# A change to a kernel

A Trainium2 kernel in Tile. Each change is traced through the code before it is run; then its result is given, and at the end why.

## The inputs

From the reference program:

~~~python
D_MODEL = 1024
BATCH = 1
SEQ = 1024
DEPTH = 1
N_META = 16
D_MIX = D_MODEL
EPS = 1e-6
DIFF_HEADS = 4
DIFF_QK_DIM = 64
DIFF_V_DIM = 2 * DIFF_QK_DIM
DIFF_WIDTH = DIFF_HEADS * DIFF_V_DIM
ATTN_BLOCK = 128
REL_BUCKETS = 32
REL_MAX_DIST = 128
HGRN_HEADS = 4
HGRN_EXPAND = 128
HGRN_WIDTH = D_MIX - DIFF_WIDTH
HGRN_HEAD_V = HGRN_WIDTH // HGRN_HEADS
HGRN_KDIM = HGRN_HEADS * HGRN_EXPAND
HGRN_CHUNK = 16
COL_SIZES = [DIFF_HEADS * 2 * DIFF_QK_DIM,
             DIFF_HEADS * 2 * DIFF_QK_DIM,
             DIFF_WIDTH,
             HGRN_KDIM,
             HGRN_KDIM,
             HGRN_WIDTH,
             HGRN_WIDTH]
IN_COLS = sum(COL_SIZES)
SPLITS = [int(s) for s in np.cumsum(COL_SIZES)[:-1]]
D_FF = 2816
CONV_WIDTH = 3
kernel_name = "hymba_diffattn_hgrn2_convffn_layer"
_drawn_inputs = setup_inputs
def setup_inputs(seed: int = 0) -> dict:
    key = jax.random.key(seed)
    ks = jax.random.split(key, 17)
    f32 = jnp.float32
    def nrm(k, shape, s):
        return jax.random.normal(k, shape, f32) * s
    def gain(k, shape):
        return 1.0 + 0.02 * jax.random.normal(k, shape, f32)
    return {
        "x": nrm(ks[0], (BATCH, SEQ, D_MODEL), 1.0),
        "meta_tokens": nrm(ks[1], (N_META, D_MODEL), 1.0),
        "rel_bias_table": nrm(ks[2], (REL_BUCKETS, DIFF_HEADS), 0.5),
        "hgrn_lb_logits": nrm(ks[3], (DEPTH + 1, HGRN_KDIM), 0.1),
        "ln_mix_pre": gain(ks[4], (DEPTH, D_MODEL)),
        "ln_mix_post": gain(ks[5], (DEPTH, D_MODEL)),
        "w_in": nrm(ks[6], (DEPTH, D_MODEL, IN_COLS), D_MODEL ** -0.5),
        "diff_lambda": nrm(ks[7], (DEPTH, 4, DIFF_QK_DIM), 0.1),
        "diff_subln": gain(ks[8], (DEPTH, DIFF_V_DIM)),
        "hgrn_gnorm": gain(ks[9], (DEPTH, HGRN_HEAD_V)),
        "w_out": nrm(ks[10], (DEPTH, D_MIX, D_MODEL), D_MIX ** -0.5),
        "ln_ffn_pre": gain(ks[11], (DEPTH, D_MODEL)),
        "ln_ffn_post": gain(ks[12], (DEPTH, D_MODEL)),
        "w_ffn_up": nrm(ks[13], (DEPTH, D_MODEL, 2 * D_FF), D_MODEL ** -0.5),
        "ffn_conv_w": nrm(ks[14], (DEPTH, CONV_WIDTH, 2 * D_FF), CONV_WIDTH ** -0.5),
        "ffn_conv_b": nrm(ks[15], (DEPTH, 2 * D_FF), 0.01),
        "w_ffn_down": nrm(ks[16], (DEPTH, D_FF, D_MODEL), D_FF ** -0.5),
    }
def setup_inputs(seed=0):
    import zlib
    import numpy as np
    out = dict(_drawn_inputs(seed))
    spreads = {}
    factors = {'ln_mix_post': 3.299,
     'diff_subln': 4.154,
     'hgrn_gnorm': 5.17,
     'ln_ffn_pre': 3.39,
     'ln_ffn_post': 4.999,
     'ffn_conv_b': 6.939}
    for name, (base, spread) in spreads.items():
        noise = np.random.default_rng([zlib.crc32(name.encode()), seed]).standard_normal(out[name].shape)
        drawn = base * np.exp(spread * noise) if base else spread * noise
        out[name] = __import__('jax').numpy.asarray(drawn.astype(out[name].dtype))
    for name, factor in factors.items():
        out[name] = (out[name] * factor).astype(out[name].dtype)
    return out
~~~

## The kernel

This version passes the check below. Parts that the changes do not touch are left out, as marked.

~~~python
import math
from contextlib import ExitStack, nullcontext
import concourse.bass as bass
import concourse.tile as tile
from concourse import mybir
from concourse._compat import with_exitstack
from concourse.masks import make_identity
F32 = mybir.dt.float32
F32R = mybir.dt.float32r
U8 = mybir.dt.uint8
AF = mybir.ActivationFunctionType
ALU = mybir.AluOpType
AX = mybir.AxisListType
PSUM = bass.MemoryType.PSUM
P = 128
META = 16
SEQ = 1024
L = META + SEQ
D = 1024
KD = D // P
DFF = 2816
NF = DFF // P
HEADS = 4
NBLK = 9
# ... lines 25 to 42 stand in the diff
    def __getattr__(self, name):
        call = getattr(self.engine, name)
        def issue(*args, **kw):
            ins = call(*args, **kw)
            return self.tc.keep_in_program_order(ins) if self.state["ordered"] else ins
        return issue
def interleave(dense, sides, fill, lead=0):
    sides = list(sides)
    live = True
    def feed(budget):
        nonlocal live
        while live and budget > 0:
            c = next(dense, False)
            if c is False:
                live = False
            elif c is None:
                return
            else:
                budget -= c
    feed(lead)
    while sides:
        for s in list(sides):
            c = next(s, False)
            if c is False:
                sides.remove(s)
                continue
            feed(fill * (c or 1))
    feed(1e12)
@with_exitstack
def layer_kernel(ctx: ExitStack, tc: tile.TileContext, x, meta, xt, relative, lbl, gpre, gpost, win,
# ... lines 73 to 75 left out
    V, A = Ordered(tc, nc.vector, state), Ordered(tc, nc.scalar, state)
    G = Ordered(tc, nc.gpsimd, state)
    T, SY = nc.tensor, nc.sync
    def pool(name, bufs, side="left", space=None):
        kw = {"side": side} if space is None else {"space": space}
# ... lines 81 to 85 left out
    A.preload_act_table_set("natural_log_exp_and_others")
    ctx.enter_context(tc.manual_schedule(engines={mybir.EngineType.PE}))
    c_cm, cp = pool("const", 1)
# ... lines 89 to 95 stand in the diff
    make_identity(nc, ident)
    eps = const([P, 1], "eps")
    G.memset(eps, EPS)
    one = const([P, 1], "one")
    G.memset(one, 1.0)
    lb = const([P, HEADS], "lb")
    omlb = const([P, HEADS], "omlb")
    nomlb = const([P, HEADS], "nomlb")
# ... lines 104 to 109 left out
    G.memset(m0.bitcast(F32), 0.0)
    m0_7 = const([P, 2, 1, 2], "m0_7", F32R)
    hsc = dp.tile([SEQ, D], F32, tag="hsc", name="hsc")
    gsc = dp.tile([DFF, SEQ], F32, tag="gsc", name="gsc")
    tsc = dp.tile([4, DFF // 2, 512], F32, tag="tsc", name="tsc")
# ... lines 115 to 123 stand in the diff
        A.copy(hi, raw)
        with nullcontext() if after is None else tc.issue_after(after.ins):
            low = (eng or G).tensor_tensor(lo, raw, hi.bitcast(F32), op=ALU.subtract)
        if eng in (None, G):
            lows.append(low)
        return low
    def load_split(src, name, where=None, bufs=4):
        raw = wp.tile([P, 512], F32, tag="wr", name=f"wr_{name}", bufs=WR)
        hi = (where or wp).tile([P, 512], F32R, tag="wh", name=f"wh_{name}", bufs=bufs)
        lo = (where or wp).tile([P, 512], F32R, tag="wl", name=f"wl_{name}", bufs=bufs)
        last_load.append(SY.dma_start(raw, src))
        split(hi, lo, raw)
        return hi, lo
    def rstd_of(dst, ss, n):
        A.activation(dst, ss, AF.Ln, bias=eps[: dst.shape[0]], scale=1.0 / n)
        return A.activation(dst, dst, AF.Exp, scale=-0.5)
    mx_cm, mxp = pool("mix", 1)
    MIX = {"X0": 2064, "X1": 2176, "X2": 2080}
    def mix_tile(tag, dt, name):
        return mxp.tile([P, MIX[tag]], dt, tag=tag, name=name)
    def gap(where, name, n):
        where.tile([P, n // 4], F32, tag=name, name=name, bufs=1)
    def long_tile(name):
        return mix_tile("X0", F32, name)
    def parts_tile(name):
        return mxp.tile([P, 2, 384], F32R, tag="ms", name=f"ms{name}", bufs=2)
    def parts_store(k, b0, b1, m, off):
        n = b1 - b0
        for l in range(2):
# ... lines 153 to 160 stand in the diff
            kk = k + NF // 2 * r
            return wdown[P * kk: P * (kk + 1), 512 * c: 512 * (c + 1)]
        def add(j, k, src):
            with tc.issue_after(lows[-1].ins):
                G.dma_start(tsc[j][P * k: P * (k + 1)], src, accum_op=ALU.add, max_dma_last_dim=512)
        def copies(k):
            for j, r, c in ((0, 0, 1), (2, 1, 1), (1, 1, 1), (3, 1, 0)):
                with tc.issue_after(last_load[-1].ins):
# ... lines 169 to 172 left out
        stages = ((0, copies), (1, firsts), (2, lambda k: add(1, k, tsc[0][P * k: P * (k + 1)])),
                  (3, lambda k: add(3, k, tsc[1][P * k: P * (k + 1)])))
# ... lines 175 to 177 left out
                if rest == 0 and 0 <= k < NF // 2:
                    do(k)
            yield
# ... lines 181 to 208 stand in the diff
    xr = []
# ... lines 210 to 226 stand in the diff
        blks = range(*GROUPS[g])
        ss = zp.tile([P, 3], F32, tag="ss", name=f"ss{g}", bufs=3)
        if g == 0:
            V.memset(ss, 1.0)
        for c, i in sorted(enumerate(blks), key=lambda b: b[1] == 0):
            r = rows(i)
            if i in on_vector:
                V.tensor_tensor(x_rows[i][:r], x_rows[i][:r], x_rows[i][:r], op=ALU.mult)
                V.reduce_sum(ss[:r, c:c + 1], x_rows[i][:r], axis=AX.X)
            else:
                A.activation(x_rows[i][:r], x_rows[i][:r], AF.Square, accum_out=ss[:r, c:c + 1])
        rstd_of(ss, ss, D)
        res = {}
        for c, i in enumerate(blks):
            r = rows(i)
            res[i] = zp.tile([P, P], F32, tag="dg", name=f"dg{i}", bufs=3)
            if i in (1, 2, 3, 6):
                A.mul(res[i], ident, ss[:, c:c + 1])
            else:
                V.tensor_scalar(res[i][:r, :r], ident[:r, :r], ss[:r, c:c + 1], None, ALU.mult)
        return res
    def x_spread(g, stats):
        pt = ps_m(f"prs{g}")
        o = 0
        for i in range(*GROUPS[g]):
            r = rows(i)
            T.matmul(pt[:, o:o + r], ones[:r], stats[i][:r, :r], start=True, stop=True)
            o += r
        return pt[:, :o]
# ... lines 256 to 264 stand in the diff
        SY.dma_start(sub8, subln)
        V.tensor_scalar(sub8, sub8, 0.8, None, ALU.mult)
        SY.dma_start(gn, gnorm)
        SY.dma_start(cwt, cw)
        SY.dma_start(cbt, cb)
        lmx = zp.tile([P, HEADS], F32, tag="lmx", name="lmx", bufs=1)
# ... lines 271 to 300 left out
        pt = ps_m(f"pb{h}")
# ... lines 302 to 307 left out
    def to_nat(dst, srcT, b0, b1, name):
        pt = ps_m(f"pn_{name}")
        j0 = max(b0, 1)
        off = start(j0) - start(b0)
# ... lines 312 to 319 left out
    def sigmoid(dst, e, src):
        A.activation(e, src, AF.Exp, scale=-1.0)
        V.tensor_scalar(e, e, BIG, None, ALU.min)
        A.activation(e, e, AF.Ln, bias=one)
        A.activation(dst, e, AF.Exp, scale=-1.0)
    late = []
    carry = []
    halved = [None]
    ends = {}
    def carried():
# ... lines 330 to 341 stand in the diff
        def ev_f(g, b0, b1, t0, t1, pt):
            fs = t["f"][:, t0:t1]
            sigmoid(fs, t["kr"][:, t0:t1], pt)
            A.activation(t["kr"][:, t0:t1], fs, AF.Identity, bias=omlb[:, h:h + 1], scale=nomlb[:, h:h + 1])
            A.activation(fs, fs, AF.Identity, bias=lb[:, h:h + 1], scale=omlb[:, h:h + 1])
        def ev_q(g, b0, b1, t0, t1, pt):
            A.mul(t["q"][:, t0:t1], pt, 128 ** -0.5)
        def ev_i(g, b0, b1, t0, t1, pt):
            ht = hp.tile([P, 384], F32, tag="ht", name=f"ht{h}_{g}", bufs=3)
            A.copy(ht[:, : t1 - t0], pt)
            late.append((t["vn"], ht, b0, b1, f"vh{h}_{g}"))
# ... lines 353 to 362 stand in the diff
    def hgrn_head(t, done=None):
        h, f, kr, vn = t["h"], t["f"], t["kr"], t["vn"]
        big = range(1, NBLK)
# ... lines 366 to 372 stand in the diff
            pr = src.rearrange("p (b two) -> p b two", two=2)
            halved[0] = G.tensor_tensor(dst, pr[:, :, 0], pr[:, :, 1], op=ALU.mult)
        halve(f, t1)
        halve(t1, t2)
        def diag():
            pt = ps_m(f"pd{h}")
# ... lines 379 to 387 left out
        def level(lev):
# ... lines 389 to 415 left out
            if lev == 2:
                off = 0
                for src, w in ((t2, 130), (None, 65), (None, 32), (None, 16), (None, 8)):
                    src = tree[-1] if w != 32 else tree[-1][:, 1:]
# ... lines 420 to 435 left out
            else:
                for g in range(4):
                    gs = slice(32 * g, 32 * g + 32)
                    ends["a"] = A.copy(am[gs, :8, gs], a32[gs])
        diag()
        yield 3
        for lev in range(1, 8):
            level(lev)
# ... lines 444 to 450 stand in the diff
            pt = ps_m(f"pk{nm}")
            nn = 3 if b1 < NBLK else 2
            for c in range(nn):
                T.transpose(pt[:, c * P:(c + 1) * P], kr[:, start(b0 + c):start(b0 + c) + P], ident)
            A.copy(kn[:, :nn], pt[:, : nn * P].rearrange("p (n c) -> p n c", c=P))
            yield
            pu = ps_m(f"pu{nm}")
# ... lines 458 to 474 left out
            on, ss = norm_tiles(nm)
            for c in range(3):
                A.activation(on[:, c], po[:, c * P:(c + 1) * P], AF.Square, accum_out=ss[:, c:c + 1])
            t0, t9 = start(b0), start(b1 - 1) + P
            tail = normed(4 + h, b0, po[:, : 3 * P].rearrange("p (n c) -> p n c", n=3), on, ss, P, 3, gn, nm, q(t0, t9), t["gate"][:, t0:t9])
            next(tail)
            yield
            if b1 == NBLK and done is None:
                carry.append(tail)
                return
# ... lines 485 to 490 stand in the diff
                if 0 <= step - g:
                    next(chains[g], None)
            yield 2.5
# ... lines 494 to 496 left out
    def norm_tiles(nm):
        return (hp.tile([P, 3, P], F32, tag="on", name=f"on{nm}", bufs=2),
                hp.tile([P, 8], F32, tag="nss", name=f"nss{nm}", bufs=2))
    def normed(k, b0, src, on, ss, C, n, gain, nm, raw=None, gate=None):
# ... lines 501 to 508 left out
        pt = ps_m(f"ss{nm}")
        W = start(b0 + n - 1) + rows(b0 + n - 1) - start(b0)
# ... lines 511 to 513 left out
        if gate is None:
            raw = on.rearrange("p n c -> p (n c)")[:, :W]
# ... lines 516 to 521 left out
        if b0 == 0:
            hl = [m0_7[:, l, 0] if k == KD - 1 else m0[:, 32 * l + 2 * k:32 * l + 2 * k + 2] for l in range(2)]
            halves(hl[0], hl[1], slice(META - 2, META))
        first = max(b0, 1)
# ... lines 526 to 535 left out
    def attn_in(h):
        qs = [ap_.tile([P, L], F32R, tag=f"q{m}", name=f"q{m}_{h}") for m in range(2)]
        ks = [ap_.tile([P, L], F32R, tag=f"k{m}", name=f"k{m}_{h}") for m in range(2)]
        vn = ap_.tile([P, NBLK, P], F32, tag="avn", name=f"avn{h}")
        G.memset(vn[:, 0], 0.0)
        rr = ap_.tile([P, 256], F32, tag="rr", name=f"rr{h}")
        own = [slice(0, 64), slice(64, 128)]
        oth = [slice(64, 128), slice(0, 64)]
        def ev_q(g, b0, b1, t0, t1, pt):
            for m in range(2):
                A.mul(qs[m][own[m], t0:t1], pt[own[m]], 0.125)
            for m in range(2):
                V.scalar_tensor_tensor(qs[m][oth[m], t0:t1], pt[own[m]], 0.125, qs[m][own[m], t0:t1].bitcast(F32), ALU.mult, ALU.subtract)
        def ev_k(g, b0, b1, t0, t1, pt):
            for m in range(2):
                A.copy(ks[m][own[m], t0:t1], pt[own[m]])
            for m in range(2):
                V.tensor_tensor(kl[m][own[m], t0:t1], pt[own[m]], ks[m][own[m], t0:t1].bitcast(F32), op=ALU.subtract)
            for m in range(2):
                A.copy(ks[m][oth[m], t0:t1], ks[m][own[m], t0:t1].bitcast(F32))
        def ev_v(g, b0, b1, t0, t1, pt):
# ... lines 557 to 563 stand in the diff
        pend = {}
        def scores(i):
            r = rows(i)
            q0 = start(i)
            W = q0 + r
            nm = f"{h}_{i}"
            pb = ap_.tile([P, 2, L], F32, tag="pb", name=f"pb{nm}", bufs=2)
# ... lines 571 to 617 left out
        def values(i):
            r = rows(i)
            q0 = start(i)
            W = q0 + r
            nm = f"{h}_{i}"
            pb = pend.pop(i)
            pieces = [list(range(j, min(j + 4, i + 1))) for j in range(0, i + 1, 4)]
            ats = []
            for pi, blks in enumerate(pieces):
# ... lines 627 to 635 left out
                lo = 1 if pi == 0 else 0
# ... lines 637 to 641 left out
        def apply(i):
            r = rows(i)
            q0 = start(i)
            W = q0 + r
# ... lines 646 to 656 left out
            on, ss, i0 = pend["on"]
# ... lines 658 to 671 left out
        for i in range(NBLK):
            if i + 2 < NBLK:
                ahead = scores(i + 2)
                yield next(ahead)
            yield from apply(i)
            if i + 2 < NBLK:
                yield from ahead
            if i + 2 == NBLK:
                yield 2
# ... lines 681 to 707 stand in the diff
    def load_raw(j, c):
        if j == 2:
            raws[j, c] = zp.tile([P, 512], F32, tag=f"wv{c}", name=f"wv{c}", bufs=1)
        else:
            raws[j, c] = wp.tile([P, 512], F32, tag="wr", name=f"wr_{tiles[j][1]}_{c}", bufs=WR)
        SY.dma_start(raws[j, c], win[tiles[j][0]][:, 512 * c: 512 * (c + 1)])
    for i in (1, 0, 2):
        load_x(i)
    open_xt(1)
    load_raw(0, 0)
    load_xt(0, 0, 4)
    SY.dma_start(gcol, gpre)
    load_raw(1, 0)
# ... lines 721 to 729 stand in the diff
    for c in range(2):
        for j in range(3):
            if j < 2:
                parts[j][c] = tuple(wp.tile([P, 512], F32R, tag=t, name=f"{t}_{tiles[j][1]}_{c}", bufs=4) for t in ("wh", "wl"))
            else:
                parts[j][c] = third[c][:, 0], third[c][:, 1]
    def w_hi(j, c, eng):
        (eng.copy if eng is A else eng.tensor_copy)(parts[j][c][0], raws[j, c])
# ... lines 738 to 758 stand in the diff
            T.matmul(pt[:, :P], ones, ones, start=True, stop=True)
    warm = ps_m("warm")
    keep_busy(warm, WARM)
    stats = x_stats(0, (0,))
    spread = {0: x_spread(0, stats)}
    keep_busy(warm, 4)
    w_hi(0, 0, G)
    w_lo(0, 0, G)
# ... lines 767 to 777 left out
    for k in range(4):
        x_lo(0, k, V)
    for c in range(2):
        w_lo(2, c, V)
    for k in range(4, KD):
        x_lo(0, k, V)
    for m in range(2):
        G.memset(az[m], 0.0)
# ... lines 786 to 814 stand in the diff
        x_norm(1, k, spread[1])
        x_hi(1, k)
    for k in range(KD):
        x_lo(1, k, G)
# ... lines 819 to 870 stand in the diff
    ident32 = hp.tile([P, 32], F32, tag="ident32", name="ident32")
    V.tensor_reduce(ident32, ident.rearrange("p (g j) -> p j g", g=4), axis=AX.X, op=ALU.add)
    am = hp.tile([P, NBLK, P], F32, tag="am", name="am")
# ... lines 874 to 883 stand in the diff
    wo_cm, wop = pool("wo", 7)
    ml_cm, mlp = pool("mixload", 1)
    y_cm, yp = pool("y0", 1)
    y0 = yp.tile([P, NBLK, 512], F32, tag="y0", name="y0")
    ssy = yp.tile([P, NBLK, 4], F32, tag="ssy", name="ssy")
    gpo0 = yp.tile([P, 512], F32, tag="gpo0", name="gpo0")
    wo_low = {}
    def load_wo(n):
        res = []
        for k in range(KD):
            raw = wp.tile([P, 512], F32, tag="wr", name=f"wor{n}_{k}", bufs=WR)
            last_load.append(SY.dma_start(raw, wout[P * k: P * (k + 1), 512 * n: 512 * (n + 1)]))
            if n == 0 and k < 2:
                hi = wp.tile([P, 512], F32R, tag="wh", name=f"woh{n}_{k}", bufs=4)
                lo = wp.tile([P, 512], F32R, tag="wl", name=f"wol{n}_{k}", bufs=4)
            elif k < 5 if n == 0 else k > 5:
                hi, lo = (wsp.tile([P, 512], F32R, tag="wd", name=f"wo{x}{n}_{k}") for x in "hl")
            else:
                hi = wop.tile([P, 512], F32R, tag="woh", name=f"woh{n}_{k}")
                lo = wop.tile([P, 512], F32R, tag="wol", name=f"wol{n}_{k}")
# ... lines 904 to 912 left out
    def out_part(m, py, wo, ks, first, last):
        r = m.shape[-1]
        for k in ks:
            hi, lo = wo[k]
# ... lines 917 to 923 left out
    def meta_part(py, wo, full):
        for k in range(KD - 1):
            hi, lo = wo[k]
# ... lines 927 to 960 left out
        py = ps_b(f"pz{p}")
        m = m0_7 if p == 0 else k7(p)
        for _ in out_part(m, py, wo0[KD - 1:], range(1), True, True):
# ... lines 964 to 970 left out
    def out_first():
# ... lines 972 to 974 left out
        for i, c in steps:
# ... lines 976 to 984 left out
            if i == 4 and c == 2:
                py = ps_in("py0_0")
                yield from meta_part(py, wo0, False)
                part = ap_.tile([P, L], F32, tag="q0", name="part")[:2, :512]
# ... lines 989 to 993 left out
    p_cm, pp = pool("ps3", 8, space=PSUM)
    def ps_b(name):
        return pp.tile([P, 512], F32, tag="b", name=name)
# ... lines 997 to 1006 left out
    raws, sums, made, marks = {}, {}, {}, {}
    def load_raw4(ft):
        raws.clear()
        for nm, m, c in (("11", ft, 0), ("22", ft + NF, 1), ("21", ft + NF, 0), ("12", ft, 1)):
# ... lines 1011 to 1014 left out
        sums[nm] = wp.tile([P, 512], F32, tag="wr", name=f"ws{nm}", bufs=WR)
        G.tensor_tensor(sums[nm], a, b, op=op)
# ... lines 1017 to 1037 left out
        where = swp if q % 2 else wp
        hi = where.tile([P, 512], F32R, tag="wh", name=f"uh{q}", bufs=4)
        lo = where.tile([P, 512], F32R, tag="wl", name=f"ul{q}", bufs=4)
        split(hi, lo, src, G if j % 2 == 0 and j and (ft > 1 or j != 4) else V, marks.get((ft - 1, 0)) if j == 1 else None)
        made[q] = (hi, lo)
    plain = {}
    def prep_plain():
        load_raw4(0)
        for j, nm in enumerate(("11", "12", "21", "22")):
            where = swp if j % 2 else wp
            hi = where.tile([P, 512], F32R, tag="wh", name=f"uh{nm}", bufs=4)
            lo = where.tile([P, 512], F32R, tag="wl", name=f"ul{nm}", bufs=4)
# ... lines 1050 to 1072 left out
    def post(i, py, free=None):
        r, t0 = tok(i)
# ... lines 1075 to 1080 left out
            a2 = bp.tile([P, D], F32, tag="a2", name=f"a2_{i}", bufs=1)
        tmp = qp.tile([P, 512], F32, tag="tmp", name=f"tmp{i}", bufs=1)
# ... lines 1083 to 1086 left out
        A.activation(s1, s1, AF.Ln, bias=ssy[:r, i, 0:1], scale=1.0 / D)
        A.activation(s1, s1, AF.Exp, scale=-0.5)
# ... lines 1089 to 1103 left out
        r, t0 = tok(i)
        a2 = a2t.pop(i)
        cs = slice(t0 - 14, t0 - 14 + r)
        for half in range(2):
# ... lines 1108 to 1120 left out
        tag, n, off = (tag + (8 * WN[p], 0)[len(tag) - 1:])[:3]
# ... lines 1122 to 1124 left out
        hi, lo = t_tiles(p, j, where, tag)
# ... lines 1126 to 1133 left out
        b11, b12, b21, b22 = (quarter(p, j) for j in (0, 7, 4, 6))
# ... lines 1135 to 1137 left out
        V.tensor_tensor(b12, b22, b12, op=ALU.subtract)
        V.tensor_tensor(b22, b22, b11, op=ALU.subtract)
# ... lines 1140 to 1145 left out
        V.tensor_tensor(b21, b21, b22, op=ALU.subtract)
# ... lines 1147 to 1150 left out
        for _ in out_part(*args):
# ... lines 1152 to 1155 left out
        py = ps_b(f"py1_{i}")
# ... lines 1157 to 1245 left out
        nm = f"{ft}_{p}"
# ... lines 1247 to 1249 left out
        pair = mxp.tile([P, 768], F32, tag="ms", name=f"xu_{nm}", bufs=2)
        x1, u2 = pair[:, :n], pair[:, WN[0]:WN[0] + n]
        u3 = xup.tile([P, WN[0]], F32, tag="u3", name=f"u3_{nm}")[:, :n]
        def mm(j, pt, first):
            hi, lo = made[7 * ft + j]
            th, tl = tt[p][j]
            for k in range(4):
                s = slice(P * k, P * (k + 1))
                T.matmul(pt, hi[:, s], th[:, k], start=(first and k == 0), stop=False, skip_group_check=True)
                T.matmul(pt, hi[:, s], tl[:, k], start=False, stop=False, skip_group_check=True)
                T.matmul(pt, lo[:, s], th[:, k], start=False, stop=(k == 3), skip_group_check=True)
        pa = bank(f"pa{nm}")[:, :n]
# ... lines 1262 to 1264 left out
        pb = bank(f"pb{nm}")[:, :n]
        mm(1, pb, True)
        marks[ft, p] = marks["last"] = V.tensor_tensor(u2, pb, x1, op=ALU.add)
        yield
        pc = bank(f"pc{nm}")[:, :n]
# ... lines 1270 to 1272 left out
        V.tensor_tensor(u3, pb, x1, op=ALU.add)
        marks["last"] = V.tensor_tensor(uu[:, n:2 * n], pc, u3, op=ALU.add)
# ... lines 1275 to 1279 left out
        marks["last"] = V.tensor_tensor(uu[:, :n], pb, x1, op=ALU.add)
        yield
        mm(6, pc, False)
        marks["last"] = V.tensor_tensor(ug[:, n:2 * n], pc, u2, op=ALU.add)
# ... lines 1284 to 1294 left out
    for _ in range(3):
# ... lines 1296 to 1314 left out
    for _ in p0:
        pass
    for _ in p1:
# ... lines 1318 to 1320 left out
    NH = NF // 2
    LOOK = 3
    ORDER = (1, 2, 5, 6, 3, 7, 4)
    keep, ready = {}, {}
# ... lines 1325 to 1359 left out
        nm = f"{pr}_{k}"
# ... lines 1361 to 1363 left out
        wh = wp.tile([P, 512], F32R, tag="wh", name=f"wh{nm}", bufs=4)
        wl = wp.tile([P, 512], F32R, tag="wl", name=f"wl{nm}", bufs=4)
# ... lines 1366 to 1394 left out
    x1 = ep.tile([P, 4, 512], F32, tag="e0", name="x1")
    u2 = ep.tile([P, 4, 512], F32, tag="e1", name="u2")
# ... lines 1397 to 1412 left out
    def mms(i, m, cs=slice(0, 512)):
        pr, k = steps[i]
        gh, gl, wh, wl = ready[i]
        s = slice(P * m, P * (m + 1))
        py, wh, wl = banks[pr][m][:, cs], wh[:, cs], wl[:, cs]
# ... lines 1418 to 1422 left out
        sq = wp.tile([P, 512], F32, tag="wr", name=f"sq{m}_{c}", bufs=WR)
        A.activation(sq, src, AF.Square, accum_out=ssd[:, m, c:c + 1])
    def rstd(m, c):
        s_ = ssd[:, m, c:c + 1]
        A.activation(s_, s_, AF.Ln, bias=ssd[:, m, 1 - c:2 - c], scale=1.0 / D)
        A.activation(s_, s_, AF.Exp, scale=-0.5)
# ... lines 1429 to 1431 left out
        A.activation(s_, s_, AF.Identity, bias=eps, scale=1.0 / D)
    def evac(pr, m, py):
        if pr == 1:
            A.copy(x1[:, m], py)
        elif pr == 2:
            V.tensor_tensor(c11[:, m], py, x1[:, m], op=ALU.add)
            squares(c11[:, m], m, 0)
            as_bias(m, 0)
            G.tensor_tensor(c11[:, m], c11[:, m], gfo[:, :512], op=ALU.mult)
        elif pr == 5:
            A.copy(x5[:, m], py)
        elif pr == 6:
            V.tensor_tensor(u2[:, m], py, x1[:, m], op=ALU.subtract)
        elif pr == 3:
            c = u2[:, m]
            V.tensor_tensor(c, c, py, op=ALU.subtract)
            squares(c, m, 1)
            s_ = rstd(m, 1)
            hh = fp.tile([P, D], F32, tag="hh", name=f"hh{m}", bufs=2)
            SY.dma_start(hh, hsc[P * m: P * (m + 1), :])
            V.scalar_tensor_tensor(hh[:, :512], c11[:, m], s_, hh[:, :512], ALU.mult, ALU.add)
            G.tensor_tensor(c, c, gfo[:, 512:], op=ALU.mult)
            V.scalar_tensor_tensor(hh[:, 512:], c, s_, hh[:, 512:], ALU.mult, ALU.add)
            SY.dma_start(out[P * m: P * (m + 1), :], hh)
        elif pr == 7:
            V.tensor_tensor(x1[:, m], py, x1[:, m], op=ALU.subtract)
            c = x5[:, m]
            V.tensor_tensor(c, x1[:, m], c, op=ALU.subtract)
            squares(c, 4 + m, 1)
            as_bias(4 + m, 1)
            G.tensor_tensor(c, c, gfo[:, 512:], op=ALU.mult)
        else:
            c = x1[:, m]
            V.tensor_tensor(c, py, c, op=ALU.subtract)
            squares(c, 4 + m, 0)
            V.tensor_tensor(c, c, gfo[:, :512], op=ALU.mult)
            s_ = rstd(4 + m, 0)
            hh = hhs[m]
            V.scalar_tensor_tensor(hh[:, :512], c, s_, hh[:, :512], ALU.mult, ALU.add)
            A.mul(x5[:, m], x5[:, m], s_)
            G.tensor_tensor(hh[:, 512:], hh[:, 512:], x5[:, m], op=ALU.add)
            SY.dma_start(out[P * (4 + m): P * (5 + m), :], hh)
    def last_rows():
        parts = slice(0, 256), slice(256, 512)
        part = ssd[:, 0, 0:1]
        s_ = ssd[:, 7, 0:1]
        for q, cs in enumerate(parts):
# ... lines 1479 to 1482 left out
            sq = wp.tile([P, 512], F32, tag="wr", name=f"sq7_{2 + q}", bufs=WR)
# ... lines 1484 to 1493 left out
        for cs in parts:
# ... lines 1495 to 1561 left out
def kernel(**inputs):
# ... lines 1563 to 1567 left out
    feed, args = {}, []
    for name in _NAMES:
        a = arrays[name]
        feed[f"in_{name}_dram"] = a
        args.append(nc.dram_tensor(f"in_{name}_dram", a.shape, mybir.dt.from_np(a.dtype), kind="ExternalInput").ap())
    args.append(nc.dram_tensor("out_0_dram", (SEQ, D), F32, kind="ExternalOutput").ap())
# ... lines 1574 to 1577 left out
~~~

## The check

Each version is built for the chip and then run in the instruction-level simulator with its race detector on. The run must end, and the outputs must be finite and agree with the reference within bounds. A version can fail by a data race, a semaphore race, a deadlock, NaN or inf, wrong values, a read of memory that it has not written, or a refusal by the build. The simulator fills memory that was never written with NaN and refuses most reads of bytes that still belong to an earlier tile. Tile gives a tile its slot at its first write; tiles of one tag take their slots in the order in which the code first writes them, while other ready work may be reordered; a deadlock over slots is found when the kernel is built.

## Change 1, to the kernel above

~~~diff
--- before.py
+++ after.py
@@ -25,18 +25,19 @@
 EPS = 1e-6
 BIG = 9.0e18
 NEG = -3.0e38
-GROUPS = [(0, 3), (3, 6), (6, 9)]
+GROUPS = [(0, 3), (3, 5), (5, 7), (7, 9)]
+CHAINS = [(0, 3), (3, 6), (6, 9)]
+HW = 256
 WN = [258, 256]
 C0 = [0, 514]
 FA, FH, FO = 840, 800, 740
 WR = 4
 WARM = 26
+FLUSH = 10
 def start(i):
     return 0 if i == 0 else META + P * (i - 1)
 def rows(i):
     return META if i == 0 else P
-def place(t):
-    return t + (0 if t < start(3) else 16)
 class Ordered:
     def __init__(self, tc, engine, state):
         self.tc, self.engine, self.state = tc, engine, state
@@ -89,7 +90,7 @@
     w_cm, wp = pool("weights", 1, "right")
     d_cm, dp = pool("scratch", 1, space=bass.MemoryType.DRAM)
     p_cm, pp = pool("ps0", 1, space=PSUM)
-    deep = {"ip": 3, "m": 5}
+    banks_of = {"ip": ("ip", 3), "m": ("m", 5)}
     def const(shape, name, dt=F32):
         return cp.tile(shape, dt, tag=name, name=name)
     ident = const([P, P], "ident")
@@ -115,9 +116,11 @@
     msc = dp.tile([NBLK, P, 2, KD * P], F32, tag="msc", name="msc")
     rsc = dp.tile([HEADS, P * 384], F32, tag="rsc", name="rsc")
     def ps_in(name):
-        return pp.tile([P, 512], F32, tag="ip", name=name, bufs=deep["ip"])
+        tag, n = banks_of["ip"]
+        return pp.tile([P, 512], F32, tag=tag, name=name, bufs=n)
     def ps_m(name):
-        return pp.tile([P, 512], F32, tag="m", name=name, bufs=deep["m"])
+        tag, n = banks_of["m"]
+        return pp.tile([P, 512], F32, tag=tag, name=name, bufs=n)
     def ps_s(name):
         return pp.tile([P, 2, 512], F32, tag="S", name=name)
     def split(hi, lo, raw, eng=None, after=None):
@@ -153,8 +156,15 @@
             SY.dma_start(msc[b0:b1, :, l, P * k:P * k + P].rearrange("b p c -> p b c"),
                          m[:, l, off:off + P * n].bitcast(F32).rearrange("p (b c) -> p b c", c=P))
     at_cm, atp = pool("at", 1)
-    gap(atp, "edge", 64)
-    ahi, alo = (atp.tile([P, KD, P * NBLK], F32R, tag=t, name=t) for t in ("ahi", "alo"))
+    gap(atp, "edge", 320)
+    def halves_tile(tag, shape):
+        return [atp.tile([P] + shape, F32R, tag=f"{tag}{x}", name=f"{tag}{x}") for x in "hl"]
+    left = halves_tile("g0", [KD, META + 2 * P]), halves_tile("g1", [KD, HW])
+    op = {nm: halves_tile(nm, [KD // 2, HW]) for nm in ("b11", "b21", "b22", "b12")}
+    def act(l, k, g):
+        if g < 2:
+            return left[g][l][:, k]
+        return op[f"b{1 + k // 4}{g - 1}"][l][:, k % 4]
     last_load, lows = [], []
     def down_sums():
         def quarter_of(k, r, c):
@@ -181,28 +191,115 @@
     wd_sums = down_sums()
     at_p_cm, ap_ = pool("attn", 1, "right")
     z_cm, zp = pool("pre", 2, "right")
-    def load_m(m, name, where=None, bufs=4):
-        return [load_split(win[m][:, 512 * c: 512 * (c + 1)], f"{name}_{c}", where, bufs) for c in range(2)]
-    def proj_group(g, parts, name, evac):
+    def span(g):
         b0, b1 = GROUPS[g]
-        t0, t1 = start(b0), start(b1 - 1) + P
-        n = t1 - t0
-        pt = ps_in(f"pi_{name}_{g}")
+        return start(b0), start(b1 - 1) + P
+    feed = {"load": iter(()), "split": iter(())}
+    raw_of, part_of = {}, {}
+    def load_next():
+        key = next(feed["load"], None)
+        if key is not None:
+            m, c = key
+            raw_of[key] = wp.tile([P, 512], F32, tag="wr", name=f"wr_{m}_{c}", bufs=WR)
+            last_load.append(SY.dma_start(raw_of[key], win[m][:, 512 * c: 512 * (c + 1)]))
+    def slot(name):
+        return tuple(wp.tile([P, 512], F32R, tag=t, name=f"{t}_{name}", bufs=4) for t in ("wh", "wl"))
+    def split_next():
+        entry = next(feed["split"], None)
+        if entry is not None:
+            key, keep = entry
+            part_of[key] = slot(f"{key[0]}_{key[1]}")
+            split(*part_of[key], raw_of[key])
+            if not keep:
+                del raw_of[key]
+                load_next()
+    def feed_of(items):
+        keys = [((m, c), len(ms) == 2) for ms, *_ in items for m in ms for c in range(2)]
+        feed.update(load=iter([k for k, _ in keys]), split=iter(keys))
+    def step(pt, w, a, first, last):
+        cost = max(115.0, 0.42 * pt.shape[-1])
+        for n, (x, y) in enumerate(((0, 0), (0, 1), (1, 0))):
+            T.matmul(pt, w[x], a[y], start=(first and n == 0), stop=(last and n == 2), skip_group_check=True)
+            yield cost
+    def plain(pt, ws, g, half=lambda: None):
         for k in range(KD):
-            yield from proj_step(pt[:, :n], parts, k, t0, t1, lambda: evac(g, b0, b1, t0, t1, pt[:, :n]))
-    def proj_step(pt, parts, k, t0, t1, evac):
-        cost = max(115.0, 0.42 * (t1 - t0))
-        hi, lo = parts[k // 4]
-        s = slice(P * (k % 4), P * (k % 4 + 1))
-        ts = slice(place(t0), place(t0) + t1 - t0)
-        T.matmul(pt, hi[:, s], ahi[:, k, ts], start=(k == 0), stop=False)
-        yield cost
-        T.matmul(pt, hi[:, s], alo[:, k, ts], start=False, stop=False)
-        yield cost
-        T.matmul(pt, lo[:, s], ahi[:, k, ts], start=False, stop=(k == KD - 1))
-        if k == KD - 1:
-            evac()
-        yield cost
+            w = [x[:, P * (k % 4): P * (k % 4 + 1)] for x in ws[k // 4]]
+            yield from step(pt, w, [act(l, k, g) for l in range(2)], k == 0, k == KD - 1)
+            if k == 3:
+                half()
+    def product(pt, w, a, first, last):
+        for k in range(4):
+            yield from step(pt, [x[:, P * k: P * (k + 1)] for x in w], [y[:, k] for y in a], first and k == 0, last and k == 3)
+    def bank(name, n=HW):
+        return ps_in(f"pi_{name}")[:, :n]
+    def left_chunk(g, ws, name, evac, half=lambda: None):
+        t0, t1 = span(g)
+        pt = bank(f"{name}_{g}", t1 - t0)
+        yield from plain(pt, ws, g, half)
+        evac(g, *GROUPS[g], t0, t1, pt)
+    def two(ms, names, evacs):
+        (mA, mB), (nA, nB), (eA, eB) = ms, names, evacs
+        a1, a2 = (part_of.pop((mA, c)) for c in range(2))
+        b1, b2 = (part_of.pop((mB, c)) for c in range(2))
+        r11, r12, r21, r22 = (raw_of.pop((m, c)) for m in ms for c in range(2))
+        G.tensor_tensor(r22, r21, r22, op=ALU.add)
+        G.tensor_tensor(r21, r11, r21, op=ALU.subtract)
+        G.tensor_tensor(r11, r22, r11, op=ALU.subtract)
+        G.tensor_tensor(r12, r12, r11, op=ALU.subtract)
+        sums = {}
+        def prepare(j, raw):
+            sums[j] = slot(f"s{j}_{mA}")
+            split(*sums[j], raw, V)
+            load_next()
+        x1, u2, w5 = (tmp[:, HW * n: HW * (n + 1)] for n in range(3))
+        yield from left_chunk(0, (a1, a2), nA, eA)
+        pa = bank(f"{nA}_a")
+        yield from product(pa, a1, op["b11"], True, True)
+        A.copy(x1, pa)
+        yield from left_chunk(1, (a1, a2), nA, eA, lambda: prepare(2, r11))
+        yield from product(pa, a2, op["b21"], False, True)
+        eA(2, 5, 7, *span(2), pa)
+        prepare(1, r22)
+        yield from left_chunk(0, (b1, b2), nB, eB)
+        pb = bank(f"{nB}_b")
+        yield from product(pb, sums[2], op["t2"], True, True)
+        V.tensor_tensor(u2, pb, x1, op=ALU.add)
+        prepare(3, r21)
+        pc = bank(f"{nB}_c")
+        yield from product(pc, sums[1], op["t1"], True, True)
+        V.tensor_tensor(w5, pc, u2, op=ALU.add)
+        prepare(4, r12)
+        yield from left_chunk(1, (b1, b2), nB, eB, split_next)
+        pd = bank(f"{nB}_d")
+        yield from product(pd, sums[3], op["t3"], True, True)
+        V.tensor_tensor(w5, pd, w5, op=ALU.add)
+        split_next()
+        yield from product(pc, sums[4], op["b22"], False, True)
+        V.tensor_tensor(x1, pc, u2, op=ALU.add)
+        eA(3, 7, 9, *span(3), x1)
+        split_next()
+        yield from product(pd, b2, op["t4"], False, True)
+        V.tensor_tensor(u2, pd, u2, op=ALU.add)
+        eB(2, 5, 9, span(2)[0], L, tmp[:, HW:])
+        split_next()
+    def one_tile(ms, names, evacs):
+        (m,), (name,), (evac,) = ms, names, evacs
+        w1, w2 = ws = [part_of.pop((m, c)) for c in range(2)]
+        x1 = tmp[:, :HW]
+        yield from left_chunk(0, ws, name, evac)
+        pa = bank(f"{name}_a")
+        yield from product(pa, w1, op["b11"], True, True)
+        A.copy(x1, pa)
+        yield from left_chunk(1, ws, name, evac)
+        yield from product(pa, w2, op["b21"], False, True)
+        evac(2, 5, 7, *span(2), pa)
+        pb = bank(f"{name}_b")
+        yield from product(pb, w1, op["t1"], True, False)
+        yield from product(pb, w2, op["b22"], False, True)
+        V.tensor_tensor(x1, pb, x1, op=ALU.add)
+        evac(3, 7, 9, *span(3), x1)
+        split_next()
+        split_next()
     gcol = zp.tile([P, KD], F32, tag="gcol", name="gcol", bufs=1)
     ones = zp.tile([P, P], F32, tag="ones", name="ones", bufs=1)
     G.memset(ones, 1.0)
@@ -210,17 +307,11 @@
     def open_xt(g):
         b0, b1 = GROUPS[g]
         w = KD * (start(b1 - 1) + P - start(b0))
-        raw = mix_tile("X1", F32, "xr0") if g == 0 else zp.tile([P, w], F32, tag=f"xr{g}", name=f"xr{g}", bufs=1)
+        raw = mix_tile("X1", F32, "xr0") if g == 0 else zp.tile([P, KD * HW], F32, tag=f"xr{g}", name=f"xr{g}", bufs=1)
         xr.append(raw[:, :w].rearrange("p (k t) -> p k t", k=KD))
-    def span(g):
-        b0, b1 = GROUPS[g]
-        return start(b0), start(b1 - 1) + P
     def load_xt(g, k0, k1):
         t0, t1 = span(g)
         SY.dma_start(xr[g][:, k0:k1], xt[:, KD * t0 + (t1 - t0) * k0:KD * t0 + (t1 - t0) * k1].rearrange("p (k t) -> p k t", k=k1 - k0))
-    def cols(g):
-        t0, t1 = span(g)
-        return slice(place(t0), place(t0) + t1 - t0)
     def load_x(i):
         SY.dma_start(x_rows[i][: rows(i)], meta if i == 0 else x[P * (i - 1): P * i, :])
     def x_stats(g, on_vector=()):
@@ -256,9 +347,9 @@
     def x_norm(g, k, pt):
         return V.scalar_tensor_tensor(xr[g][:, k], xr[g][:, k], gcol[:, k:k + 1], pt, ALU.mult, ALU.mult)
     def x_hi(g, k):
-        return A.copy(ahi[:, k, cols(g)], xr[g][:, k])
+        return A.copy(act(0, k, g), xr[g][:, k])
     def x_lo(g, k, eng):
-        return eng.tensor_tensor(alo[:, k, cols(g)], xr[g][:, k], ahi[:, k, cols(g)].bitcast(F32), op=ALU.subtract)
+        return eng.tensor_tensor(act(1, k, g), xr[g][:, k], act(0, k, g).bitcast(F32), op=ALU.subtract)
     def smalls():
         lg = zp.tile([P, 2, HEADS], F32, tag="lg", name="lg", bufs=1)
         SY.dma_start(lg, lbl)
@@ -330,12 +421,16 @@
         tails = list(carry)
         carry.clear()
         return tails
+    def hgrn_tiles(h):
+        return [((16 + h, 12 + h),), ((20 + h, 24 + h),)]
+    def attn_tiles(h):
+        return [((4 + h, h),), ((8 + h,),)]
     def hgrn_in(h):
         t = {
             "f": hp.tile([P, L], F32, tag="f", name=f"f{h}"),
             "kr": hp.tile([P, L], F32, tag="kr", name=f"kr{h}"),
             "vn": hp.tile([P, NBLK, P], F32, tag="vn", name=f"vn{h}"),
-            "q": long_tile(f"hq{h}")[:, :L],
+            "q": hp.tile([P, L], F32, tag="hq", name=f"hq{h}"),
             "h": h,
         }
         G.memset(t["vn"][:, 0], 0.0)
@@ -353,10 +448,10 @@
         def ev_g(g, b0, b1, t0, t1, pt):
             if g == 0:
                 t["gate"] = hp.tile([P, L], F32, tag="gate", name=f"gate{h}")
-            s = hp.tile([P, 384], F32, tag="sg", name=f"sg{h}_{g}")[:, : t1 - t0]
+            s = hp.tile([P, 512], F32, tag="sg", name=f"sg{h}_{g}")[:, : t1 - t0]
             sigmoid(s, s, pt)
             V.tensor_tensor(t["gate"][:, t0:t1], pt, s, op=ALU.mult)
-        return t, [(16 + h, f"hf{h}", ev_f), (12 + h, f"hq{h}", ev_q), (20 + h, f"hi{h}", ev_i), (24 + h, f"hg{h}", ev_g)]
+        return t, [((16 + h, 12 + h), (f"hf{h}", f"hq{h}"), (ev_f, ev_q)), ((20 + h, 24 + h), (f"hi{h}", f"hg{h}"), (ev_i, ev_g))]
     def flush():
         while late:
             to_nat(*late.pop(0))
@@ -366,7 +461,7 @@
         t1 = hp.tile([P, L // 2], F32, tag="tt", name=f"tt{h}")
         t2 = hp.tile([P, 384], F32, tag="ht", name=f"t2{h}", bufs=3)[:, : L // 4]
         tree = [f, t1, t2]
-        a32 = hp.tile([P, 384], F32, tag="sg", name=f"a32{h}")[:, :256].rearrange("p (n c) -> p n c", n=8)
+        a32 = hp.tile([P, 512], F32, tag="sg", name=f"a32{h}")[:, :256].rearrange("p (n c) -> p n c", n=8)
         def q(t0, t1_):
             return t["q"][:, t0:t1_]
         def halve(src, dst):
@@ -444,7 +539,7 @@
             yield 3
         states = {0: None}
         def chain(g):
-            b0, b1 = GROUPS[g]
+            b0, b1 = CHAINS[g]
             blks = range(b0, b1)
             nm = f"{h}_{g}"
             kn = hp.tile([P, 3, P], F32, tag="ht", name=f"kn{nm}", bufs=3)
@@ -485,6 +580,7 @@
             yield from tail
             if done is not None:
                 done.update(blks)
+        flush()
         chains = [chain(g) for g in range(3)]
         for step in range(6):
             for g in range(3):
@@ -557,7 +653,7 @@
             vt = ap_.tile([P, 384], F32, tag="vt", name=f"vt{h}_{g}", bufs=1)
             A.copy(vt[:, : t1 - t0], pt)
             late.append((vn, vt, b0, b1, f"va{h}_{g}"))
-        return (qs, ks, vn, rr), [(h, f"dq{h}", ev_q), (4 + h, f"dk{h}", ev_k), (8 + h, f"dv{h}", ev_v)]
+        return (qs, ks, vn, rr), [((4 + h, h), (f"dk{h}", f"dq{h}"), (ev_k, ev_q)), ((8 + h,), (f"dv{h}",), (ev_v,))]
     def attn(h, tens):
         qs, ks, vn, rr = tens
         SY.dma_start(rr, rsc[h][127:127 + P * 383].rearrange("(p c) -> p c", c=383)[:, :256])
@@ -681,27 +777,26 @@
             if i + 1 < NBLK:
                 yield from values(i + 1)
         carry.append(pend.pop("tail"))
-    def dense(tiles, preload=None, side=iter(())):
-        parts = preload
-        for idx, (m, name, evac) in enumerate(tiles):
-            if parts is None:
-                parts = load_m(m, name)
-            nxt = load_m(tiles[idx + 1][0], tiles[idx + 1][1]) if idx + 1 < len(tiles) else None
-            next(side, None)
-            for g in range(3):
-                for step, c in enumerate(proj_group(g, parts, name, evac)):
-                    if step == (8 if idx or g else 14):
-                        flush()
-                    yield c
-            parts = nxt
-    t_a, tiles = attn_in(0)
+    def dense(items, side=iter(())):
+        age = 0
+        for ms, names, evacs in items:
+            for _ in ms:
+                next(side, None)
+            for c in (two if len(ms) == 2 else one_tile)(ms, names, evacs):
+                age = age + 1 if late else 0
+                if age == FLUSH:
+                    flush()
+                    age = 0
+                yield c
+    t_a, ((_, _, (ev_k0, ev_q0)), (_, _, (ev_v0,))) = attn_in(0)
+    tiles = (0, "dq0", ev_q0), (4, "dk0", ev_k0), (8, "dv0", ev_v0)
     third = [ap_.tile([P, 4, 512], F32R, tag="pb", name=f"w3{c}", bufs=2) for c in range(2)]
     far = [mix_tile("X0", F32, "x0")]
     open_xt(0)
     far.append(mix_tile("X2", F32, "x2"))
     slots = [t[:, D * n:D * n + D] for t in far for n in range(2)]
-    spare = zp.tile([P, KD * 3 * P], F32, tag="xr2", name="xm", bufs=1)
-    x_rows = {0: spare[:, :D], 5: spare[:, D:2 * D]}
+    spare = zp.tile([P, KD * HW], F32, tag="xr3", name="xm", bufs=1)
+    x_rows = {0: zp.tile([P, D], F32, tag="xm0", name="xm0", bufs=1), 5: spare[:, :D]}
     for n, i in enumerate((1, 2, 3, 4, 6, 7, 8)):
         x_rows[i] = slots[n % 4]
     raws, parts = {}, [[None, None] for _ in range(3)]
@@ -721,9 +816,9 @@
     load_xt(0, 4, 8)
     for j, c in ((0, 1), (1, 1), (2, 0), (2, 1)):
         load_raw(j, c)
-    for i in (3, 4, 5):
+    for i in (3, 4):
         load_x(i)
-    bias = spare[:64, 2 * D:2 * D + 388]
+    bias = spare[:64, D:D + 388]
     SY.dma_start(bias, relative)
     for c in range(2):
         load_xt(1, 4 * c, 4 * c + 4)
@@ -738,21 +833,26 @@
     def w_lo(j, c, eng):
         eng.tensor_tensor(parts[j][c][1], raws[j, c], parts[j][c][0].bitcast(F32), op=ALU.subtract)
     class Kinds:
-        def __init__(self, j, g, bank):
+        def __init__(self, j, g, bank, after=None):
             self.j, self.g = j, g
             self.t0, self.t1 = span(g)
-            self.cs = cols(g)
-            self.pt = bank(f"pi_{tiles[j][1]}_{g}")[:, : self.t1 - self.t0]
-            self.n = 0
-        def mm(self, k, w, a):
-            T.matmul(self.pt, parts[self.j][k // 4][w][:, P * (k % 4): P * (k % 4 + 1)], a[:, k, self.cs],
-                     start=(self.n == 0), stop=(self.n == 3 * KD - 1))
+            self.b0, self.b1 = GROUPS[g]
+            n = self.t1 - self.t0
+            self.all = bank(f"pi_{tiles[j][1]}_{g}") if after is None else after.all
+            o = 0 if after is None else HW
+            self.pt, self.n, self.opens = self.all[:, o:o + n], 0, after is None
+            self.whole = self.pt
+            if after is not None:
+                self.whole, self.b0, self.t0 = self.all, after.b0, after.t0
+        def mm(self, k, w, l):
+            T.matmul(self.pt, parts[self.j][k // 4][w][:, P * (k % 4): P * (k % 4 + 1)], act(l, k, self.g),
+                     start=(self.opens and self.n == 0), stop=(self.n == 3 * KD - 1), skip_group_check=True)
             self.n += 1
-        def part(self, half, w, a):
+        def part(self, half, w, l):
             for k in range(4 * half, 4 * half + 4):
-                self.mm(k, w, a)
+                self.mm(k, w, l)
         def out(self):
-            tiles[self.j][2](self.g, *GROUPS[self.g], self.t0, self.t1, self.pt)
+            tiles[self.j][2](self.g, self.b0, self.b1, self.t0, self.t1, self.whole)
     state["ordered"] = True
     def keep_busy(pt, n):
         for _ in range(n):
@@ -786,29 +886,36 @@
     tbb = bias_casts(bias)
     stats = x_stats(1)
     tbb = tbb, one_hot(bias)
+    for i in (5, 6):
+        load_x(i)
+    open_xt(2)
+    for c in range(2):
+        load_xt(2, 4 * c, 4 * c + 4)
+    for i in (7, 8):
+        load_x(i)
     dq, dk, dv = first = [Kinds(j, 0, ps_in) for j in range(3)]
     for k in range(4):
-        dq.mm(k, 0, ahi)
-        dq.mm(k, 1, ahi)
-        dk.mm(k, 0, ahi)
+        dq.mm(k, 0, 0)
+        dq.mm(k, 1, 0)
+        dk.mm(k, 0, 0)
     for kd in (dq, dk):
-        kd.part(1, 0, ahi)
-    dk.part(0, 1, ahi)
+        kd.part(1, 0, 0)
+    dk.part(0, 1, 0)
     def low_parts(*ks):
         for k in ks:
             for kd in (dq, dk):
-                kd.mm(k, 0, alo)
+                kd.mm(k, 0, 1)
     for kd in (dq, dk):
-        kd.part(1, 1, ahi)
+        kd.part(1, 1, 0)
     for half in range(2):
-        dv.part(half, 0, ahi)
+        dv.part(half, 0, 0)
     low_parts(0, 1, 2, 3)
     for half in range(2):
-        dv.part(half, 1, ahi)
+        dv.part(half, 1, 0)
     low_parts(4, 5, 6, 7)
     spread[1] = x_spread(1, stats)
     for half in range(2):
-        dv.part(half, 0, alo)
+        dv.part(half, 0, 1)
     x_norm(1, 0, spread[1])
     x_hi(1, 0)
     for k in range(1, KD):
@@ -819,52 +926,92 @@
     second = [Kinds(j, 1, ps_m) for j in range(3)]
     for k in range(KD):
         for kd in second:
-            kd.mm(k, 0, ahi)
-            kd.mm(k, 1, ahi)
+            kd.mm(k, 0, 0)
+            kd.mm(k, 1, 0)
         if k == 5:
             bias_table(0, *tbb)
-    for i in (6, 7, 8):
-        load_x(i)
-    open_xt(2)
+    stats = x_stats(2)
+    open_xt(3)
     for c in range(2):
-        load_xt(2, 4 * c, 4 * c + 4)
-    stats = x_stats(2)
+        load_xt(3, 4 * c, 4 * c + 4)
     for kd in first:
         kd.out()
     spread[2] = x_spread(2, stats)
     for k in range(KD):
-        last_norm = x_norm(2, k, spread[2])
-        last_hi = x_hi(2, k)
+        x_norm(2, k, spread[2])
+        x_hi(2, k)
         x_lo(2, k, G)
     for kd in second:
         for half in range(2):
-            kd.part(half, 0, alo)
+            kd.part(half, 0, 1)
         if kd is second[0]:
             flush()
+    stats = x_stats(3)
+    for kd in second:
         kd.out()
-    dq, dk, dv = [Kinds(j, 2, ps_in) for j in range(3)]
-    for kd in (dq, dk):
-        for k in range(KD):
-            kd.mm(k, 0, ahi)
-            kd.mm(k, 1, ahi)
+    dq, dk = third = [Kinds(j, 2, ps_in) for j in range(2)]
+    for k in range(KD):
+        for kd in third:
+            kd.mm(k, 0, 0)
+            kd.mm(k, 1, 0)
+    spread[3] = x_spread(3, stats)
+    for k in range(KD):
+        last_norm = x_norm(3, k, spread[3])
+        last_hi = x_hi(3, k)
+        x_lo(3, k, G)
+    flush()
+    for kd in third:
+        for half in range(2):
+            kd.part(half, 0, 1)
     for h in range(1, HEADS):
         bias_table(h, *tbb)
-    flush()
-    for kd in (dq, dk):
+    items = []
+    for h in range(HEADS):
+        items += [hgrn_tiles(h)] if h == 0 else [attn_tiles(h), hgrn_tiles(h)]
+    feed_of([item for group in items for item in group])
+    for _ in range(4):
+        load_next()
+    fourth = [Kinds(kd.j, 3, None, kd) for kd in third]
+    for kd in fourth:
+        for k in range(KD):
+            kd.mm(k, 0, 0)
+            kd.mm(k, 1, 0)
+    for kd in fourth:
         for half in range(2):
-            kd.part(half, 0, alo)
+            kd.part(half, 0, 1)
         kd.out()
-    for w, a in ((0, ahi), (1, ahi), (0, alo)):
-        for half in range(2):
-            dv.part(half, w, a)
-    dv.out()
+    f2, f3 = xr[2], xr[3]
+    G.tensor_tensor(f2[:, :4], f3[:, :4], f2[:, :4], op=ALU.subtract)
+    V.tensor_tensor(f3[:, :4], f3[:, 4:], f3[:, :4], op=ALU.subtract)
+    V.tensor_tensor(f3[:, 4:], f3[:, 4:], f2[:, :4], op=ALU.subtract)
+    for _ in range(4):
+        split_next()
+    G.tensor_tensor(f2[:, 4:], f2[:, 4:], f3[:, 4:], op=ALU.subtract)
+    for g, b in ((2, ps_in), (3, ps_m)):
+        dv = Kinds(2, g, b)
+        for w, l in ((0, 0), (1, 0), (0, 1)):
+            for half in range(2):
+                dv.part(half, w, l)
+            if w:
+                flush()
+        dv.out()
+    def shared(tag, off, name):
+        t = mix_tile(tag, F32R, name)[:, off:off + 2 * D].rearrange("p (l k c) -> p l k c", l=2, k=4)
+        return [t[:, l] for l in range(2)]
+    op["t2"] = shared("X1", 112, "t2")
+    op["t1"] = shared("X2", 32, "t1")
+    op["t4"] = shared("X0", 0, "t4")
+    op["t3"] = halves_tile("b12", [KD // 2, HW])
+    for nm, src in (("t2", f3[:, 4:]), ("t1", f2[:, :4]), ("t3", f3[:, :4]), ("t4", f2[:, 4:])):
+        split(*op[nm], src, V)
+    tmp = atp.tile([P, 3 * HW], F32, tag="tmp", name="tmp")
     state["ordered"] = False
     with tc.issue_after(last_norm.ins), tc.issue_after(last_hi.ins):
         smalls()
         lam_terms()
     close(z_cm, p_cm)
     p_cm, pp = pool("ps", 2, space=PSUM)
-    deep.update(ip=2, m=2)
+    banks_of.update(ip=("x", 4), m=("x", 4))
     h_cm, hp = pool("hgrn", 1, "right")
     mask = hp.tile([P, 5, 16], U8, tag="mask", name="mask")
     SY.dma_start(mask, masks)
@@ -874,10 +1021,10 @@
     G.memset(am, 0.0)
     for h in range(HEADS):
         t_h, tiles_h = hgrn_in(h)
-        interleave(dense(tiles_h, None, wd_sums), [attn(h, t_a)] + carried(), FA, 1500)
+        interleave(dense(tiles_h, wd_sums), [attn(h, t_a)] + carried(), FA, 1500)
         if h < HEADS - 1:
             t_a, tiles_a = attn_in(h + 1)
-            interleave(dense(tiles_a, None, wd_sums), [hgrn_head(t_h)] + carried(), FH, 1500)
+            interleave(dense(tiles_a, wd_sums), [hgrn_head(t_h)] + carried(), FH, 1500)
     close(at_cm)
     ws_cm, wsp = pool("wosplit", 6)
     gap(wsp, "gap0", 384)
~~~

### Trace

1. The hunks in order.
- Constants: `GROUPS` becomes four groups, spans 0:272, 272:528, 528:784, 784:1040; `CHAINS`, `HW = 256`, `FLUSH = 10`; `place` goes.
- PSUM tags come from `banks_of`; pool "ps" gets one tag "x" of 4 banks.
- Pool "at": `ahi`/`alo` become `left` and `op` quarters, plus `tmp`.
- `proj_group` becomes `feed`, `two` (a seven-product scheme), `one_tile`; tags "wr", "wh", "wl".
- `open_xt`, `x_hi`, `x_lo` use `act`.
- hgrn: "hq" moves to `hp`, "sg" widens to 512, `flush()` before the chains.
- `dense` flushes by `age`; `x_rows`, `bias` are moved; `Kinds` gains `after`.
- The prologue has four groups, sums in `xr[2]`, `xr[3]`, and `t1..t4`.

2. `act(l, k, g)`: g=2 gives `b11` (k<4) and `b21`; g=3 gives `b12` and `b22`. All are written by `x_hi`/`x_lo` before any matmul in code order.

3. Algebra of `two`. Activations: t1 = B12−B11, t3 = B22−B12 (computed before `f3[:, 4:]` changes), t2 = B22−B12+B11, t4 = B21−t2. Weights: S1 = A21+A22, S3 = A11−A21, S2 = S1−A11, S4 = A12−S2; each line reads `r11` before or after its overwrite as required.
- `pa` = A11B11+A12B21 = C11.
- u2 = S2·t2+P1. With t1 = B12−B11, the standard T2 = B22−T1 = t2, which matches.
- x1 = S1t1+S4B22+u2 = C12.
- w5 = P5+u2+P7 = C22, at `tmp[:, 512:768]`, tokens 784:1040.
- u2 = P7+A22(B21−T2)+u2 = C21, at `tmp[:, 256:512]`, tokens 528:784.
- `one_tile`: w1(B12−B11)+w2B22+w1B11 = w1B12+w2B22. Correct.

4. Does the 512-wide `eB` call fit? `eB` is `ev_q` or `ev_g`. `ev_g` has "sg" at 512; `ht` and `vt` (384) only see widths 272 or 256 through `eA` and `one_tile`. Fits.

5. Operand legality. `ev_q` of `attn_in` holds
`V.scalar_tensor_tensor(qs[m][oth[m], t0:t1], pt[own[m]], 0.125, qs[m][own[m], ...])`. With `pt` now `tmp` in SBUF, both inputs start at `own[m]`: the same partition, 0 or 64. The Trainium skill, "VectorE: DVE Perf Modes", states that the refusal and hang concern inputs with different start partitions; only the output differs here. `ev_k` with `x1` also uses `own[m]` on both inputs. Legal. The new V adds take one PSUM input each.

6. PSUM accumulation. `pa` is read by `A.copy(x1, pa)` and then continued with `start=False`; `left_chunk(1)` in between opens a different live tile, hence a different bank. In `fourth`, `opens` is false and columns 256:512 were cleared of bits by the `start=True` in `third`; the Trainium skill, "PSUM — Partial Sum Buffer", states that such a matmul overwrites. Columns 0:256 are complete by then. Sound.

7. PSUM slots, tag "x", 4 banks shared with sides. `two` holds at most two at once (`pa` or `pc` plus a chunk, or `pc` and `pd`; `pb` is read at once). Sides had 2 "m" slots before. PE is in manual order, so a side tile held across a yield matters: two chains plus a carried tail could add up, and those lines are left out. Prologue "ip" (3): `first` is evacuated before `third`; dv g=2 takes the third bank. No cycle is shown.

8. "wr" slots (4) and "wh"/"wl" slots (4). Four loads fill "wr" after the prologue raws are split. The four `split_next()` calls take slots after `parts[0..1]` are last read by `fourth`; `dv` uses `parts[2]` in tag "pb". In `two`: `prepare(2)` runs after k=3 of chunk 1, where a1 is last read. `prepare(1)` follows the last read of a2. `prepare(3)` follows `pb`, freeing sums[2]; `prepare(4)` follows `pc`, freeing sums[1]. The first `split_next` follows b1's last read; the others follow sums[3], sums[4], b2. Each `prepare` frees a raw before `load_next`. `prepare(2, r11)` frees r11 only after the GpSimd line on `r12` has read it, which is earlier in code. At one_tile: keys (8+h,0),(8+h,1) are split by the first two calls with `keep` false, each loading one more; the third and fourth calls split the first tile of the next pair, whose raws were loaded by `prepare` 3 and 4. `one_tile` ends with two more splits, raws already loaded. Every `raw_of[key]` exists at use.

9. `late` and "vt" (bufs=1). Prologue: `first` out (vt0), flush after second[0], second out (vt1), flush, dv2 flush (empty), vt2, dv3 flush at w=1, vt3, flushed after 10 steps of `dense`. In `one_tile`: evac 0, then 12 steps of `pa`, flush at 10. Evac 1 follows 24 steps, then 12 steps, evac 2, 24 steps, evac 3. The last entry stays in `late` into the next `dense`, flushed at step 10. Is `vn` read before that? `apply`/`values` for blocks 7, 8 come many yields later, and `lead = 1500` feeds about 13 steps of 115 first; `age` is reset per call. Flushed in time. For `ev_i` the last evac is followed by 12 steps, and the new `flush()` covers the chains.

10. `x_rows`. `slots[n % 4]`: rows 1,2,3,4 take slots 0..3, rows 6,7,8 take slots 0,1,2. Rows 6, 7, 8 load after `x_stats(1)`, so rows 1, 2, 3 are consumed. `spare` (tag "xr3", row 5 and `bias`) is last named in `x_stats(2)` and `one_hot(bias)`. Whether `tbb` keeps views into `spare`, read by `bias_table(1..3)` after `open_xt(3)`, is in left-out lines; the DMA would only wait on the SP queue, yet PE's `third`/`fourth` order places `x_spread(3)` before `bias_table`, and only V's `x_norm(3)` depends on the load. That would cycle if V evacuates the tables; the names `bias_casts`, `one_hot` return new results, and it is not decidable here.

11. `ss` in `x_stats`: groups of 2 write columns 0:2 only, while `rstd_of(ss, ss, D)` reads all 3 columns of `[P, 3]`. The memset stands under `if g == 0:`. Before the change groups 1 and 2 had three full blocks, so all three columns were written. Now `range(*GROUPS[1])` is blocks 3, 4: `accum_out=ss[:r, c:c + 1]` for c = 0, 1. Column 2 of `ss1` is written by nothing, and `A.activation(dst, ss, AF.Ln, ...)` reads the whole tile. Tag "ss" has bufs=3, so `ss1` lands in a slot no earlier "ss" tile used: never-written memory. Lines 229-230 and 238 are unchanged context, outside the diff. The same holds for `ss2`; `ss3` reuses the slot of `ss0` and reads bytes of that earlier tile, which the simulator refuses. The NaN in column 2 is not used downstream, so the defect is the read itself.

12. `t1..t4`: "X1" 112+2048 = 2160 ≤ 2176; "X2" 32+2048 = 2080; "X0" 2048 ≤ 2064. `t3` re-takes "b12" after dv3's reads. SBUF: pool "at" goes from 73,728 B to 17,408+16,384+32,768+3,072 = 69,632 B; `hp` grows by 4,160+512 B; the `xr` and `xm0` tiles of `zp` go from 24,576 B to 28,672 B. The total cannot be formed.

13. Weighing. A slot deadlock (steps 7, 10) or a space refusal would come first but rests on unseen lines. The read of `ss` column 2 in `x_stats(1)` occurs on every schedule, and `x_stats(3)` reads stale bytes of `ss0`. The forecast is a read of memory not written by the tile.

Verdict before the run: it reads memory that it has not written, or goes out of bounds (chance of passing: 12 in 100).

### Result

The version read memory that it had not written, or went out of bounds.

~~~text
RuntimeError: Attempt to read data for sbuf tensor ss1_264 (id: 70) accessed memory that's partially uninitialized
~~~

## Trying a fix

Step 11 found it: the message's `ss1` is the `[P, 3]` tile of `x_stats(1)`, whose two-block group leaves column 2 unwritten. `rstd_of` must read only columns that have a block. Slicing by `len(blks)` also covers `ss2` and `ss3` and adds no instruction.

~~~diff
--- before.py
+++ after.py
@@ -327,5 +327,6 @@
             else:
                 A.activation(x_rows[i][:r], x_rows[i][:r], AF.Square, accum_out=ss[:r, c:c + 1])
-        rstd_of(ss, ss, D)
+        used = ss[:, :len(blks)]
+        rstd_of(used, used, D)
         res = {}
         for c, i in enumerate(blks):
~~~

Groups 1 to 3 now read columns 0 and 1, both written by `accum_out`; group 0 keeps its memset and three columns. No tile, slot or instruction is added. The run had got past the build, so a space refusal or a slot deadlock is unlikely. What the early stop may have hidden is a race or a wrong value in the seven-product scheme, whose algebra holds in step 3. Chance of passing: 77 in 100.

The patched version passed the check.

The run confirms the cause and bears out the forecast: with the slice the check passes (not run on a chip). For the check the patch cures the fault, since `rstd_of` no longer names the unwritten column; it adds no order and gives up neither an overlap nor a part of the change. `ss2` and `ss3` are mended by the same slice, though no run tested them alone.

## Why change 1 failed

The rule comes from the message: in the simulator most instructions may not read a range that is partly unwritten, whether or not the values are used later.

The same lines passed before the change because `(3, 6)` and `(6, 9)` held three blocks of 128 rows each, and `V.memset(ss, 1.0)` covered the short block of group 0.

By the code a chip would not be harmed: the two activations have no accumulator output, and the `dg` tiles take only columns below `len(blks)`.

On a chip. Only the checker objects to this; by the code and the pages no harm to the result on a chip follows (not run).

The trace in hindsight. Step 11 decided it. The runs did not show its claim on `ss3`, a read of an earlier tile's bytes, because the first run stopped at group 1.

Step 1 says that `open_xt` uses `act`, which is false: of the three named there only `x_hi` and `x_lo` do, and `open_xt` only changes the raw tile that it opens. Step 12 leaves out the `edge` gap tile, which the change grows from 64 to 320 bytes per partition; with it pool "at" goes from 73,792 B to 69,952 B, which changes nothing in the verdict.

Steps 7 and 10 rested on left-out lines, and step 12 formed no total. The failing version had built, and the patched version passed, which settles the slot deadlock and space doubts for this check.

To carry over. When a change alters how many blocks a group holds, check every fixed-width tile that is filled one column per block and then read whole: the columns written for each group must cover the range of the instruction that reads it.
